# A change to a kernel

A Trainium2 kernel in raw Bass for eight cores. Each change is traced through the code before it is run; then its result is given, and at the end why.

## The inputs

From the reference program:

~~~python
D_MODEL = 1024
BATCH = 1
SEQ = 512
DEPTH = 1
MEM_LEN = 256
EPS = 1e-6
ROPE_THETA = 10000.0
HG_HEADS = 4
HG_DK = 128
HG_DV = 128
HG_WIDTH = HG_HEADS * HG_DK
HG_CHUNK = 64
DSA_HEADS = 8
DSA_Q_LORA = 256
DSA_KV_LORA = 128
DSA_NOPE = 64
DSA_ROPE = 32
DSA_VDIM = 64
DSA_WIDTH = DSA_HEADS * DSA_VDIM
IDX_HEADS = 8
IDX_DIM = 64
TOPK_MAX = 256
Q_BLOCK = 128
MEM_HEADS = 4
MEM_DH = 128
MEM_WIDTH = MEM_HEADS * MEM_DH
D_FF = 4 * D_MODEL
N_BRANCH = 3
IN_SPLITS = (HG_WIDTH, HG_WIDTH, HG_WIDTH, HG_WIDTH,
             DSA_Q_LORA, DSA_KV_LORA, DSA_ROPE, IDX_DIM, IDX_HEADS,
             MEM_WIDTH,
             N_BRANCH * D_MODEL)
IN_WIDTH = sum(IN_SPLITS)
kernel_name = 'hybrid_hgrn2_dsa_memxattn_block'
_drawn_inputs = setup_inputs
def setup_inputs(seed: int = 0) -> dict:
    key = jax.random.key(seed)
    ks = jax.random.split(key, 32)
    f32 = jnp.float32
    def nrm(k, shape, fan_in):
        return jax.random.normal(k, shape, f32) * fan_in ** -0.5
    def gain(k, shape):
        return 1.0 + 0.05 * jax.random.normal(k, shape, f32)
    L = DEPTH
    return {
        'x': jax.random.normal(ks[0], (BATCH, SEQ, D_MODEL), f32),
        'mem': jax.random.normal(ks[1], (BATCH, MEM_LEN, D_MODEL), f32),
        'attn_norm_w': gain(ks[2], (L, D_MODEL)),
        'w_in': nrm(ks[3], (L, D_MODEL, IN_WIDTH), D_MODEL),
        'hgrn_lower_bounds': 0.5 * jax.random.normal(ks[4], (L + 1, HG_WIDTH), f32),
        'hgrn_out_norm_w': gain(ks[5], (L, HG_WIDTH)),
        'dsa_q_norm_w': gain(ks[6], (L, DSA_Q_LORA)),
        'dsa_kv_norm_w': gain(ks[7], (L, DSA_KV_LORA)),
        'dsa_kidx_norm_w': gain(ks[8], (L, IDX_DIM)),
        'dsa_w_uq': nrm(ks[9], (L, DSA_Q_LORA, DSA_HEADS, DSA_NOPE), DSA_Q_LORA),
        'dsa_w_qr': nrm(ks[10], (L, DSA_Q_LORA, DSA_HEADS, DSA_ROPE), DSA_Q_LORA),
        'dsa_w_uk': nrm(ks[11], (L, DSA_HEADS, DSA_NOPE, DSA_KV_LORA), DSA_NOPE),
        'dsa_w_uv': nrm(ks[12], (L, DSA_HEADS, DSA_KV_LORA, DSA_VDIM), DSA_KV_LORA),
        'dsa_w_qidx': nrm(ks[13], (L, DSA_Q_LORA, IDX_HEADS, IDX_DIM), DSA_Q_LORA),
        'mem_norm_w': gain(ks[14], (L, D_MODEL)),
        'w_mem_kv': nrm(ks[15], (L, D_MODEL, 2 * MEM_WIDTH), D_MODEL),
        'w_br_hgrn': nrm(ks[16], (L, HG_WIDTH, D_MODEL), HG_WIDTH),
        'w_br_dsa': nrm(ks[17], (L, DSA_WIDTH, D_MODEL), DSA_WIDTH),
        'w_br_mem': nrm(ks[18], (L, MEM_WIDTH, D_MODEL), MEM_WIDTH),
        'w_out': nrm(ks[19], (L, D_MODEL, D_MODEL), D_MODEL),
        'mlp_norm_w': gain(ks[20], (L, D_MODEL)),
        'w_mlp_up': nrm(ks[21], (L, D_MODEL, D_FF), D_MODEL),
        'w_mlp_down': nrm(ks[22], (L, D_FF, D_MODEL), D_FF),
        'final_norm_w': gain(ks[23], (D_MODEL,)),
    }
def setup_inputs(seed=0):
    import zlib
    import numpy as np
    out = dict(_drawn_inputs(seed))
    spreads = {}
    factors = {'hgrn_out_norm_w': 15.557,
     'dsa_q_norm_w': 3.111,
     'dsa_kv_norm_w': 5.195,
     'dsa_kidx_norm_w': 3.577,
     'mem_norm_w': 8.0,
     'mlp_norm_w': 3.957}
    for name, (base, spread) in spreads.items():
        noise = np.random.default_rng([zlib.crc32(name.encode()), seed]).standard_normal(out[name].shape)
        drawn = base * np.exp(spread * noise) if base else spread * noise
        out[name] = __import__('jax').numpy.asarray(drawn.astype(out[name].dtype))
    for name, factor in factors.items():
        out[name] = (out[name] * factor).astype(out[name].dtype)
    return out
~~~

## The kernel

This version passes the check below. Parts that the changes do not touch are left out, as marked.

~~~python
from contextlib import ExitStack
import numpy as np
from concourse import mybir
CORES = 8
P = 128
D = 1024
T = 512
M = 256
Q = T // CORES
KT, TT, MT = D // P, T // P, M // P
EPS = 1e-6
H = 4
HP = H // 2
LEVELS = [32, 16, 8, 4, 2, 1]
NL = len(LEVELS)
DH = 8
JH = DH // 2
NOPE, ROPE, VD, LAT, QL, IDX = 64, 32, 64, 128, 256, 64
# ... lines 19 to 21 left out
SM = QL + DH + LAT + QK
# ... lines 23 to 26 left out
MEM_SCALE = P ** -0.5
NEG = -1.0e30
TAKEN = -3.0e38
GROUPS = 4
N = 512
V_ATTN, V_MEM, V_MLP, V_LB = 0, KT, 2 * KT, 3 * KT
V_Q, V_KV, V_HG = V_LB + 2 * H, V_LB + 2 * H + QL // P, V_LB + 2 * H + QL // P + 1
N_COLS = V_HG + H
N_PROJ = 2 * JH * (QK + NOPE)
UNIT = 2048
PE_ORDER = ([("hf", 0, 0), ("hf", 0, 1), ("sm", 0, 0), ("sm", 0, 1), ("gate", 2, 0), ("gate", 2, 1), ("ms",),
# ... lines 38 to 40 left out
            [("sc", j) for j in range(JH)] +
            [("mrs",), ("hv", 0, 0), ("gate", 0, 3), ("hqg", 0), ("hv", 0, 1), ("hqg", 1)] +
# ... lines 43 to 50 stand in the diff
             ("PT", 3), ("pv", 2), ("ocT",), ("pv", 3), ("br", 2), ("br", 1)] +
            [("out",), ("up", 0), ("hss",)] +
            [s for g in range(1, GROUPS) for s in (("up", g), ("uT", g - 1))] +
            [("down", 0), ("fin",), ("uT", GROUPS - 1)] + [("down", g) for g in range(1, GROUPS)] + [("yss",)])
UNITS_OF = {"sm": 1, "hf": 1, "proj": 2, "km": 1, "vm": 1, "mq": 2, "hqg": 1, "hv": 1, "gate": 1, "br": 2,
            "out": 4, "up": 4, "down": 4}
# ... lines 57 to 64 stand in the diff
BY_HALVES = (("br", 1), ("out",))
# ... lines 66 to 72 stand in the diff
SAME_BANK = {("rs",): ("ms",)}
def banks_of(step):
    name, at = step[0], step[1:]
    if name in SPREAD_OVER_TWO:
        return [(name, t) for t in range(SPREAD_OVER_TWO[name])] if not any(at) else []
    if step in WITHIN:
        return WITHIN[step]
    if step in BY_HALVES:
        return [step + (side,) for side in SIDES]
    if name in ("hf", "km"):
        return [(name, 2 * at[0] + at[1])]
    if name in IN_PARTS:
# ... lines 85 to 92 stand in the diff
    if name in SPREAD_OVER_TWO:
        return max(i for i, step in enumerate(PE_ORDER) if step[0] == name)
    if name in ("pv", "down"):
        return max(i for i, step in enumerate(PE_ORDER) if step[0] == name)
# ... lines 97 to 103 left out
    for at, step in enumerate(PE_ORDER):
        for n, key in enumerate(banks_of(step)):
# ... lines 106 to 112 left out
def last_bank(step):
    name, at = step[0], step[1:]
# ... lines 115 to 121 stand in the diff
        return (name, 2 * at[0] + 1)
    if name in IN_PARTS:
        return step[:-1] if at[-1] == PARTS - 1 else None
    return banks_of(step)[-1]
def unit_table():
    units, first, counted = [], {}, 0
    for step in PE_ORDER:
        if step[0] in IN_SIDES and step[2] == 1:
# ... lines 130 to 134 left out
        first[step] = len(units)
        count = UNITS_OF.get(step[0], 0)
# ... lines 137 to 142 stand in the diff
    return units, first
def last_step(step):
# ... lines 145 to 147 left out
    for n, (step, _, signal) in enumerate(units):
        if step[0] in ("hf", "km"):
            halves += [(n, 0, ("full", banks_of(step)[0])), (n, 1, signal)]
        elif step[0] in SPLIT:
# ... lines 152 to 154 left out
def hybrid_block(nc, x, xown, mem, stream, w_uk, wuv, const, rope_k, rope_q, levmask, mask, cols, rows, final_rows, out):
    f32, r32 = mybir.dt.float32, mybir.dt.float32r
    ALU, ACT, AX = mybir.AluOpType, mybir.ActivationFunctionType, mybir.AxisListType
    TURN = bank_turns()
    UNITS, FIRST = unit_table()
    HALVES = split_table(UNITS)
    top = [-(-nc.sbuf_base // 32) * 32]
    def region(size):
        at = top[0]
        top[0] += -(-size // 32) * 32
        return at
    def place(name, shape, at=None, dt=f32):
        size = int(np.prod(shape[1:])) * 4
        return nc.alloc_sbuf_tensor_at(name, shape, dt, offset=region(size) if at is None else at)
    RING_AT = [region(UNIT * 4) for _ in range(SLOTS)]
    HI_AT = region(UNIT * 4)
# ... lines 171 to 180 stand in the diff
    col = place("col", [P, N_COLS])
    stat = place("stat", [P, 192])
# ... lines 183 to 186 left out
    XS_AT = region(16384)
# ... lines 188 to 192 left out
    uT = place("uT", [P, GROUPS, N], XS_AT)
# ... lines 194 to 199 left out
    V_AT = region(8192)
    v = place("v", [P, TT, H * P], V_AT)
    w_hi += [place(f"w_hi{2 + n}", [P, UNIT // 2], V_AT + n * UNIT * 2, r32) for n in range(2)]
    MH_AT, ML_AT, KV_AT, FREE_AT = XH_AT, XH_AT + 8192, XL_AT, XL_AT + 8192
    mn_hi = place("mn_hi", [P, KT, M], MH_AT, r32)
    mn_lo = place("mn_lo", [P, KT, M], ML_AT, r32)
    lev = place("lev", [P, NL, H * Q], KV_AT)
# ... lines 207 to 220 left out
    mqT = place("mqT", [P, HP * P], TMP2_AT)
    oc = place("oc", [P, HP * P], TMP1_AT)
    ocT = place("ocT", [P, HP * P], TMP2_AT)
    QX_AT = region(6656)
    cq = place("cq", [Q, QL], QX_AT)
    qi = place("qi", [P, JH, IDX], QX_AT + 2560)
# ... lines 227 to 240 stand in the diff
    final_row = place("final_row", [Q + 1, N], RELU_AT + 2048)
    WORK_AT, BIAS_AT = region(2048), region(2048)
    work = place("work", [P, T], WORK_AT)
    res = place("res", [P, N], WORK_AT)
    x_rb = place("x_rb", [P, T], BIAS_AT)
    bias = place("bias", [P, T], BIAS_AT)
    obT = place("obT", [P, JH, Q], BIAS_AT)
    GLA_AT, HG_AT = region(8192), region(5120)
# ... lines 249 to 251 left out
    S = place("S", [P, H * P], GLA_AT)
    qT = place("qT", [P, H * Q], GLA_AT + 2048)
    qd = place("qd", [P, H * Q], GLA_AT + 3072)
# ... lines 255 to 261 stand in the diff
    hg = place("hg", [P, HP * P], HG_AT + 3072)
    oa = place("oa", [P, HP * P], HG_AT + 3072)
    oaT = place("oaT", [P, HP * P], HG_AT + 4096)
    h1 = place("h1", [P, N], HG_AT)
    hT = place("hT", [P, N], HG_AT + 2048)
    GATE_AT = region(6 * N * 4)
    junk_act = place("junk_act", [P, QL], GATE_AT)
    gate = {br: place(f"gate{br}", [P, N], GATE_AT + n * N * 4) for n, br in enumerate((2, 0, 1))}
    levk = place("levk", [P, NL, H * Q], GATE_AT + 6144)
    merged = place("merged", [P, N], GATE_AT + 6144)
    gated = place("gated", [P, N], GATE_AT + 8192)
    mgT = place("mgT", [P, N], GATE_AT + 10240)
    if top[0] > nc.sbuf_top:
        raise ValueError(f"{top[0] - nc.sbuf_top} bytes too many")
    after_vm = (("full", ("vm", MT - 1)), ("vm", 1, 1))
    extra = [(("full", ("hv", TT - 1)), FREE_AT, ("hv", 1, 1), None), (("mem", KT), MEM_AT, ("S",), None),
             (("full", ("kdT", TT - 1)), XS_AT, ("kdT", TT - 1), ("lg", 0)),
             (("full", ("S",)), XS_AT + 8192, ("S",), ("PT", 0)),
             (("full", ("o",)), V_AT, ("o",), None), (("full", ("o",)), GLA_AT, ("o",), None),
             (after_vm[0], MH_AT, after_vm[1], None), (after_vm[0], ML_AT, after_vm[1], None),
             (after_vm[0], HI_AT, after_vm[1], None), (("full", ("mO",)), KV_AT, ("mO",), None),
             (("full", ("pv",)), XS_AT + 8192, ("pv", JH - 1), None)]
    early = [(None, GATE_AT + 2 * N * 4, None, ("hv", 1, 1))]
    places = [(None, at, None, None) for at in RING_AT] + extra + early
    slots = [place(f"slot{n}", [P, UNIT], spot[1]) for n, spot in enumerate(places)]
# ... lines 287 to 290 left out
    slot_of, before = [], []
    for n, (step, _, signal) in enumerate(UNITS):
# ... lines 293 to 302 left out
    ident, fold = cst[:, 0:P], cst[:, P:2 * P]
    st = [0]
    def stats(n):
        st[0] += n
        return stat[:, st[0] - n:st[0]]
    one, tick = stats(1), stats(1)
# ... lines 309 to 313 left out
    o_ms, o_rs = stats(HP), stats(HP)
    newton = stats(12)
    lbx = stats(6 * H)
    c0, c1, c2, c3 = stats(H), stats(H), stats(H), stats(H)
    w_raw, w_idx = stats(DH), stats(JH)
    m_max, m_nb, m_sum, m_inv = stats(HP), stats(HP), stats(HP), stats(HP)
# ... lines 320 to 326 stand in the diff
    def half(h, per):
        return slice(Q * (h // per), Q * (h // per) + Q)
    ctx = ExitStack()
    with ctx:
        bank = [ctx.enter_context(nc.psum_tensor(f"bank{n}", [P, N], f32)) for n in range(BANKS)]
        def sem(name):
            return ctx.enter_context(nc.semaphore(name))
        bank_full = [sem(f"bank_full{n}") for n in range(BANKS)]
        bank_taken = [sem(f"bank_taken{n}") for n in range(BANKS)]
        slot_in = [sem(f"slot_in{s}") for s in range(len(slots))]
        unit_used, half_used, first_hi_made, first_lo_made, hi_made, sm_lo_made, split_done = (
            sem("unit_used"), sem("half_used"), sem("first_hi_made"), sem("first_lo_made"), sem("hi_made"),
            sem("sm_lo_made"), sem("split_done"))
# ... lines 340 to 347 stand in the diff
            sem("one_set"), sem("x_lo_made"), sem("x_squared"), sem("x_summed"), sem("x_rstd"))
        m_squared, m_added, m_summed, m_rstd, mn_lo_made = (
            sem("m_squared"), sem("m_added"), sem("m_summed"), sem("m_rstd"), sem("mn_lo_made"))
        lb_diff, lb_exp, lb_ready = sem("lb_diff"), sem("lb_exp"), sem("lb_ready")
        s_squared, s_mean, s_rstd = sem("s_squared"), sem("s_mean"), sem("s_rstd")
        lat_normed, keys_roped, cq_normed = sem("lat_normed"), sem("keys_roped"), sem("cq_normed")
        q_roped, relu_used = sem("q_roped"), sem("relu_used")
        f_ready, log_f_ready, summed, decayed, kd_ready = (
            sem("f_ready"), sem("log_f_ready"), sem("summed"), sem("decayed"), sem("kd_ready"))
        lev_diff, lev_exp, lev_ready, A_ready, qd_ready = (
            sem("lev_diff"), sem("lev_exp"), sem("lev_ready"), sem("A_ready"), sem("qd_ready"))
# ... lines 359 to 368 stand in the diff
        def taken(e, key):
            n, _, _, after = TURN[key]
            e.wait_ge(bank_taken[n], after)
# ... lines 372 to 386 left out
        def first_parts(k0, k1):
            cs = slice(k0 * 2 * P, k1 * 2 * P)
            return slots[slot_of[0]][:, cs], w_hi01[:, cs], w_lo[slot_of[0]][:, cs]
        def bank_of(key):
            return bank[TURN[key][0]]
        def take(instruction, key):
            instruction.then_inc(bank_taken[TURN[key][0]], 1)
        block = ctx.enter_context(nc.Block())
        @block.sync
        def _(sp):
            def load(n):
                s = slot_of[n]
                if before[n]:
# ... lines 400 to 406 stand in the diff
                if kind == "x":
                    sp.dma_start(xr[:, k0:k1, :],
                                 x[:, k0 * T:k1 * T].rearrange("p (k t) -> p k t", t=T)).then_inc(front_in[c], 16)
                else:
                    cs = slice(k0 * 2 * P, k1 * 2 * P)
                    sp.dma_start(slots[slot_of[0]][:, cs], stream[0][:, cs]).then_inc(front_in[c], 16)
            for n in range(1, len(UNITS)):
                step, at, _ = UNITS[n]
                if step == ("sm", 0, 0):
                    sp.dma_start(slots[slot_of[n]][:, 0:2 * SM], stream[n][:, 0:2 * SM]).then_inc(first_half_in, 16)
                if step == ("sm", 1, 0):
                    sp.dma_start(ident, const).then_inc(ident_in, 16)
                if at == 0 and step == ("proj",):
                    sp.dma_start(row[:], rows).then_inc(rows_in, 16)
                    sp.dma_start(rk[:], rope_k.rearrange("p (t c) -> p t c", t=TT)).then_inc(rows_in, 16)
                if step == ("gate", 0, 0):
# ... lines 423 to 440 stand in the diff
        def _(pool):
            count = [0]
            def link(instruction):
                count[0] += 1
                instruction.then_inc(pool_step, 1)
                pool.wait_ge(pool_step, count[0])
            halves_split = [3]
            def split(count):
                for n in range(halves_split[0], halves_split[0] + count):
                    whole, hi, lo = half_parts(n)
                    pool.wait_ge(hi_made, n - 1)
                    pool.tensor_tensor(lo, whole, hi.bitcast(f32), ALU.subtract).then_inc(split_done, 1)
                halves_split[0] += count
# ... lines 454 to 495 left out
        def _(pe):
            def free(key):
                n, _, before_, _ = TURN[key]
                if before_:
                    pe.wait_ge(bank_taken[n], before_)
            def filled(instruction, key):
                instruction.then_inc(bank_full[TURN[key][0]], 1)
            def weights(step, n):
                at = FIRST[step] + n
                pe.wait_ge(slot_in[slot_of[at]], 16 * turn_of[at])
                return slots[slot_of[at]]
# ... lines 507 to 512 left out
            def done_with(instruction, step, n):
                tell(instruction, UNITS[FIRST[step] + n][2])
# ... lines 515 to 526 left out
            def packed(step, key, lhs, width, at=0, ks=2, units=None, first=0, total=None, ready=(), ahead={}):
                units = UNITS_OF[step[0]] if units is None else units
                total = units * ks if total is None else total
                for n in range(units):
                    if n in ahead:
                        ahead[n]()
                    if n in ready:
                        taken(pe, ready[n])
                    w = weights(step, n)
                    for kk in range(ks):
                        kx = first + n * ks + kk
                        for side in range(2):
                            ws = (kk * 2 + side) * width
                            last = pe.matmul(bank_of(key)[side * Q:(side + 1) * Q, at:at + width], lhs(n * ks + kk),
                                             w[:, ws:ws + width], start=kx == 0, stop=kx == total - 1)
                    done_with(last, step, n)
# ... lines 543 to 567 left out
            def of_rows(tile, n):
                c, h = ROWS_OF_HALVES[n] % 4, ROWS_OF_HALVES[n] // 4
                return tile[:, c * P + h * Q:c * P + h * Q + Q]
# ... lines 571 to 593 left out
            for step in PE_ORDER:
# ... lines 595 to 749 left out
                elif name == "kdT":
# ... lines 751 to 764 stand in the diff
                        taken(pe, ("hv", t))
                    free(step)
                    for h in range(H):
                        hs = slice(h * P, (h + 1) * P)
# ... lines 769 to 771 left out
                    filled(last, step)
# ... lines 773 to 785 stand in the diff
                    pe.wait_ge(oa_ready, HP)
                    transposes(step, blocks(oa, HP))
                elif name == "br":
# ... lines 789 to 826 left out
                elif name == "up":
                    if at[0] == 0:
                        taken(pe, ("hT", "left"))
# ... lines 830 to 841 stand in the diff
                    free(step)
                    for side in range(2):
# ... lines 844 to 850 left out
                elif name == "down":
# ... lines 852 to 859 stand in the diff
            def link(instruction):
                count[0] += 1
                instruction.then_inc(act_step, 1)
                act.wait_ge(act_step, count[0])
            def copy(dst, key, src=None, scale=1.0):
                full(act, key)
                take(act.activation(dst, bank_of(key)[:] if src is None else src, ACT.Copy, scale=scale), key)
            def split(n):
                at, side, _ = HALVES[n]
                whole, hi, _ = half_parts(n)
                if n == 2:
                    act.wait_ge(first_half_in, 16)
                else:
# ... lines 873 to 878 stand in the diff
            act.wait_ge(lb_diff, 1)
            act.activation(lbx[:, 3 * H:5 * H], lbx[:, H:3 * H], ACT.Exp).then_inc(lb_exp, 1)
            act.wait_ge(first_in, 16)
            for c, (kind, k0, k1) in enumerate(FRONT):
# ... lines 883 to 886 left out
                else:
                    for kk in range(k0, k1):
                        act.activation(x_hi[:, kk, :], xr[:, kk, :], ACT.Copy,
                                       scale=col[:, V_ATTN + kk:V_ATTN + kk + 1]).then_inc(x_hi_made, 1)
# ... lines 891 to 967 left out
            act.activation(eb[:], bo[:], ACT.Exp).then_inc(decayed, 1)
            copy(m_rb[:], ("mrs",), bank_of(("mrs",))[:, 0:M])
# ... lines 970 to 994 stand in the diff
            split(15)
            full(act, ("o",))
            for j in range(HP):
                act.activation(tg[:, 0:P], bank_of(("o",))[:, j * P:(j + 1) * P], ACT.Square, scale=P ** -0.5,
                               accum_out=o_ms[:, j:j + 1]).then_inc(o_squared, 1)
                act.wait_ge(o_squared, j + 1)
            split(16)
            split(17)
            copy(mqT[:], ("mqT",), bank_of(("mqT",))[:, 0:HP * P])
# ... lines 1004 to 1041 left out
            for g in range(GROUPS):
                up_relu(g)
# ... lines 1044 to 1051 stand in the diff
            def link(instruction):
                count[0] += 1
                instruction.then_inc(dve_step, 1)
                dve.wait_ge(dve_step, count[0])
# ... lines 1056 to 1095 left out
            take(dve.tensor_scalar(x_ms, bank_of(("ms",))[:, 0:TT], 1.0 / D, EPS, ALU.mult, ALU.add), ("ms",))
# ... lines 1097 to 1169 left out
            dve.tensor_copy(b_last, b[:, :, T - 1]).then_inc(summed, 1)
            for j in range(JH):
                taken(dve, ("sc", j))
                if j == 0:
                    dve.tensor_scalar(work[:], relu[:, 0, :], w_idx[:, 0:1], None, ALU.mult).then_inc(relu_used, 1)
                else:
# ... lines 1176 to 1218 stand in the diff
                take(dve.tensor_tensor(kmT[:, h, :], bank_of(("km", h))[:, 0:M], m_rb[:], ALU.mult), ("km", h))
            dve.wait_ge(o_squared, HP)
            dve.tensor_scalar(o_ms, o_ms, EPS, None, ALU.add).then_inc(o_mean, 1)
            dve.wait_ge(o_rstd, 1)
            for j in range(HP):
                js = slice(j * P, (j + 1) * P)
                dve.scalar_tensor_tensor(oa[:, js], bank_of(("o",))[:, js], o_rs[:, j:j + 1], silu[:, js], ALU.mult,
                                         ALU.mult).then_inc(oa_ready, 1)
            dve.wait_ge(oa_ready, HP)
            take(dve.memset(newton[:, 0:1], 0.0), ("o",))
            weight = col[:, V_HG:V_HG + H].unsqueeze(2).to_broadcast([P, H, Q])
            full(dve, ("oaT",))
            take(dve.scalar_tensor_tensor(oaT[:].rearrange("p (h t) -> p h t", t=Q),
                                          bank_of(("oaT",))[:, 0:HP * P].rearrange("p (h t) -> p h t", t=Q), 0.5, weight,
                                          ALU.mult, ALU.mult), ("oaT",))
# ... lines 1234 to 1278 left out
            for n, side in enumerate(SIDES):
                key, cs = ("out", side), slice(n * N // 2, (n + 1) * N // 2)
# ... lines 1281 to 1287 left out
                                       bank_of(key)[:, 0:N // 2].rearrange("p (c t) -> p c t", t=Q), weight, ALU.mult), key)
            full(dve, ("hss",))
# ... lines 1290 to 1305 stand in the diff
    s, t = s[:Q], t[:, :Q]
    levmask = np.concatenate([(s // (2 * m) == t // (2 * m)) & (s % (2 * m) < m) & (t % (2 * m) >= m) for m in LEVELS]
                             + [s == t], axis=1).astype(np.float32)
    own = core * Q + np.arange(Q)
    place = np.concatenate([own, own[0] - (T - Q) + np.arange(T - Q)])
# ... lines 1311 to 1319 left out
        return np.concatenate(out, axis=1).astype(np.float32)
    rope_k = table(np.maximum(place, 0)).reshape(TT, P, QK).transpose(1, 0, 2).reshape(P, TT * QK)
    return const, levmask, mask, rope_k, table(np.concatenate([own, own]))
def weight_units(a):
    w_in, w_kv = a["w_in"][0], a["w_mem_kv"][0]
    hq, hf, hv, hg, sm = (n * H * P for n in range(5))
# ... lines 1326 to 1345 left out
    hqg = np.concatenate([w_in[:, c + s * hh:c + (s + 1) * hh] for s in range(2) for c in (hq, hg)], axis=1)
    br = {0: "w_br_hgrn", 1: "w_br_dsa", 2: "w_br_mem"}
    up, down = a["w_mlp_up"][0], a["w_mlp_down"][0]
    made = {}
    for step in PE_ORDER:
# ... lines 1351 to 1372 left out
            made[step] = by_rows(a[br[n]][0], 2)
        elif name == "out":
# ... lines 1375 to 1380 stand in the diff
    stream = np.zeros((len(units), P, UNIT), np.float32)
# ... lines 1382 to 1398 left out
    for core in range(CORES):
        const, levmask, mask, rope_k, rope_q = shape_constants(core)
        own = tokens[core * Q:(core + 1) * Q]
# ... lines 1402 to 1404 left out
        turned = x.T.reshape(KT, P, T).transpose(1, 0, 2).reshape(P, KT * T)
        packed = np.concatenate([own[:, 0:N], own[:, N:D]], axis=0)
# ... lines 1407 to 1423 left out
~~~

## The check

Each version is built for the chip and then run in the instruction-level simulator with its race detector on. The run must end, and the outputs must be finite and agree with the reference within bounds. A version can fail by a data race, a semaphore race, a deadlock, NaN or inf, wrong values, a read of memory that it has not written, or a refusal by the build. The simulator fills memory that was never written with NaN and refuses most reads of bytes that still belong to an earlier tile.

## Change 1, to the kernel above

~~~diff
--- before.py
+++ after.py
@@ -43,8 +43,7 @@
             [("kdT", t) for t in range(TT)] +
             [("hqg", 2), ("hv", 1, 0), ("hqg", 3), ("hv", 1, 1), ("qT",), ("gate", 1, 0), ("S",), ("gate", 1, 1),
              ("gate", 1, 2), ("mq",), ("gate", 1, 3)] +
-            [("lev", h) for h in range(H)] +
-            [("km", 0, 0), ("km", 0, 1), ("o",), ("km", 1, 0), ("km", 1, 1), ("mqT",), ("qa", 0), ("qa", 1),
+            [("km", 0, 0), ("km", 0, 1), ("lev", 0), ("lev", 1), ("km", 1, 0), ("o",), ("km", 1, 1), ("mqT",), ("qa", 0), ("qa", 1),
              ("vm", 0, 0), ("vm", 0, 1), ("oaT",), ("br", 0), ("vm", 1, 0), ("vm", 1, 1),
              ("mL",), ("lg", 0), ("lg", 1), ("mP",), ("lg", 2), ("lg", 3),
              ("PT", 0), ("mO",), ("PT", 1), ("pv", 0), ("PT", 2), ("pv", 1),
@@ -57,8 +56,8 @@
 WIDTH_OF = {"sm": KT // 2 * SM, "proj": N_PROJ}
 SPLIT = ("sm", "hf", "km", "vm", "hv")
 IN_SIDES = ("sm", "hf", "km", "vm", "hv")
-FRONT = (("w", 0, 4), ("x", 0, 2), ("x", 2, 4), ("w", 4, 8), ("x", 4, 6), ("x", 6, 8))
-HI_OF = (0, 1, 2, 3, 0, 1, 2, 3, 0, 1, 2, 0, 1, 0, 1, 0, 1, 0, 1, 0)
+FRONT = (("w", 0, 2), ("x", 0, 2), ("w", 2, 4), ("x", 2, 4), ("w", 4, 8), ("x", 4, 6), ("x", 6, 8))
+HI_OF = (0, 1, 2, 3, 0, 1, 2, 3, 0, 1, 2, 0, 1, 4, 0, 1, 0, 1, 0, 1)
 SPREAD_OVER_TWO = {"sm": TT, "vm": MT, "hv": TT}
 ROWS_OF_HALVES = (0, 1, 4, 5, 2, 3, 6, 7)
 SIDES = ("left", "right")
@@ -66,7 +65,8 @@
 WITHIN = {("br", 2): [("ob",), ("br", 2)], ("br", 1): [("br", 1, "left"), ("mgT", "left"), ("br", 1, "right")],
           ("out",): [("mgT", "right"), ("out", "left"), ("hT", "left"), ("out", "right")],
           ("up", 0): [("hT", "right"), ("up", 0)]}
-SLOTS = 8
+LAST = ("down", GROUPS - 1)
+SLOTS = 9
 BANKS = 8
 PARTS = 4
 IN_PARTS = ("gate", "hqg")
@@ -85,8 +85,10 @@
         return [step[:-1]] if at[-1] == 0 else []
     if name == "proj":
         return [("qir",), ("qn",)]
-    if name in ("pv", "down"):
+    if name == "pv":
         return [(name,)] if at[0] == 0 else []
+    if name == "down":
+        return [(name, side) for side in SIDES] if at[0] == 0 else []
     return [step]
 def filled_in(key, n):
     name = key[0]
@@ -115,7 +117,7 @@
     if name == "pv":
         return ("pv",) if at[0] == JH - 1 else None
     if name == "down":
-        return ("down",) if at[0] == GROUPS - 1 else None
+        return ("down", "right") if at[0] == GROUPS - 1 else None
     if name in SPREAD_OVER_TWO:
         return (name, SPREAD_OVER_TWO[name] - 1) if at[0] == 1 else None
     if name in ("hf", "km"):
@@ -137,6 +139,8 @@
         for n in range(count):
             if n == count - 1 and (last_bank(step) or step[0] in IN_SIDES):
                 units.append((step, n, ("full", last_bank(step))))
+            elif step == LAST and n == count // 2 - 1:
+                units.append((step, n, ("full", ("down", "left"))))
             else:
                 counted += 1
                 units.append((step, n, ("used", counted)))
@@ -171,10 +175,9 @@
     w_hi = [place(f"w_hi{n}", [P, UNIT // 2], HI_AT + n * UNIT * 2, r32) for n in range(2)]
     w_hi01 = place("w_hi01", [P, UNIT], HI_AT, r32)
     cst = place("cst", [P, 2 * P])
-    lmask = place("lmask", [Q, (NL + 1) * Q])
-    causal = place("causal", [P, T])
     RK_AT = region(JH * P * 4)
     rk = place("rk", [P, TT, QK], RK_AT)
+    lmask = place("lmask", [P, (NL + 1) * Q], RK_AT)
     qaT = place("qaT", [P, JH, P], RK_AT)
     rq = place("rq", [P, QK])
     row = place("row", [P, IDX])
@@ -227,14 +230,17 @@
     qr = place("qr", [P, JH, ROPE], QX_AT + 4096)
     qn = place("qn", [P, JH * NOPE], QX_AT + 5632)
     uk = place("uk", [P, DH // 2 * LAT], QX_AT)
+    v_odd = place("v_odd", [P, H // 2 * P], QX_AT + 2048)
     u = place("u", [P, 2, N], QX_AT)
     uv = place("uv", [P, DH * VD], QX_AT + 4096)
     XO_AT = region(N * 4)
     xo = place("xo", [P, N], XO_AT)
     xsum = place("xsum", [P, T], XO_AT)
+    causal = place("causal", [P, T], XO_AT)
     RELU_AT = region(4096)
     relu = place("relu", [P, 2, T], RELU_AT)
-    Am = place("Am", [Q, 2, (NL + 1) * Q], RELU_AT)
+    w_hi += [place("w_hi4", [P, UNIT // 2], RELU_AT, r32)]
+    Am = place("Am", [P, H // 2, (NL + 1) * Q], RELU_AT)
     mPT = place("mPT", [P, HP * M], RELU_AT)
     mP = place("mP", [P, HP, M], RELU_AT + 2048)
     olatT = place("olatT", [P, JH * P], RELU_AT)
@@ -255,7 +261,7 @@
     eb = place("eb", [P, H * Q], GLA_AT + 4096)
     bo = place("bo", [P, H * Q], GLA_AT + 5120)
     ko = place("ko", [P, H * Q], GLA_AT + 6144)
-    A = place("A", [Q, H, Q], GLA_AT + 7168)
+    A = place("A", [P, H // 2, Q], GLA_AT + 7168)
     hq = place("hq", [P, HP * P], HG_AT)
     tg = place("tg", [P, HP * P], HG_AT + 1024)
     silu = place("silu", [P, HP * P], HG_AT + 2048)
@@ -320,7 +326,7 @@
     m8 = stats(8)
     d_max, d_sum, d_inv = stats(JH), stats(JH), stats(JH)
     h_ss, h_ms, h_r2 = stats(1), stats(1), stats(1)
-    y_ss, y_ms, y_rs = stats(1), stats(1), stats(1)
+    y_ss, y_ms, y_rs = stats(2), stats(1), stats(1)
     def own(h):
         at = (h % HP) * P + (h // HP) * Q
         return slice(at, at + Q)
@@ -340,8 +346,8 @@
         x_hi_made, xq_made, mn_hi_made, own_scales_made, forget_made = (
             sem("x_hi_made"), sem("xq_made"), sem("mn_hi_made"), sem("own_scales_made"), sem("forget_made"))
         front_in = [sem(f"front_in{c}") for c in range(len(FRONT))]
-        first_half_in, mem_in, ident_in, first_in, rows_in, rq_in, masks_in, uk_in, uv_in, xo_in, final_in = (
-            sem("first_half_in"), sem("mem_in"), sem("ident_in"), sem("first_in"), sem("rows_in"), sem("rq_in"),
+        first_half_in, last_half_in, mem_in, ident_in, first_in, rows_in, rq_in, masks_in, uk_in, uv_in, xo_in, final_in = (
+            sem("first_half_in"), sem("last_half_in"), sem("mem_in"), sem("ident_in"), sem("first_in"), sem("rows_in"), sem("rq_in"),
             sem("masks_in"), sem("uk_in"), sem("uv_in"), sem("xo_in"), sem("final_in"))
         dve_step, act_step, pool_step = sem("dve_step"), sem("act_step"), sem("pool_step")
         one_set, x_lo_made, x_squared, x_summed, x_rstd = (
@@ -359,10 +365,11 @@
         o_squared, o_mean, o_rstd, oa_ready = sem("o_squared"), sem("o_mean"), sem("o_rstd"), sem("oa_ready")
         m_maxed, m_exped = sem("m_maxed"), sem("m_exped")
         d_maxed, d_exped, d_normed = sem("d_maxed"), sem("d_exped"), sem("d_normed")
-        merged_ready, h_squared, fold_made, causal_made = (
-            sem("merged_ready"), sem("h_squared"), sem("fold_made"), sem("causal_made"))
-        y_ready, y_squared, y_mean, y_rstd, res_ready, stored = (
-            sem("y_ready"), sem("y_squared"), sem("y_mean"), sem("y_rstd"), sem("res_ready"), sem("stored"))
+        merged_ready, h_squared, fold_made, causal_made, lmask_in, lmask_made, v_odd_made, bias_made = (
+            sem("merged_ready"), sem("h_squared"), sem("fold_made"), sem("causal_made"), sem("lmask_in"), sem("lmask_made"),
+            sem("v_odd_made"), sem("bias_made"))
+        weighed, y_squared, y_mean, y_rstd, res_ready, stored = (
+            sem("weighed"), sem("y_squared"), sem("y_mean"), sem("y_rstd"), sem("res_ready"), sem("stored"))
         def full(e, key):
             n, fills, _, _ = TURN[key]
             e.wait_ge(bank_full[n], fills)
@@ -400,7 +407,9 @@
                     used(sp, before[n])
                 step, _, _ = UNITS[n]
                 width = WIDTH_OF.get(step[0], UNIT)
-                at = width // 2 if step == ("sm", 0, 0) else 0
+                at = width // 2 if step == ("sm", 0, 0) or n == len(UNITS) - 1 else 0
+                if n == len(UNITS) - 1:
+                    sp.dma_start(slots[s][:, 0:at], stream[n][:, 0:at]).then_inc(last_half_in, 16)
                 sp.dma_start(slots[s][:, at:width], stream[n][:, at:width]).then_inc(slot_in[s], 16)
             sp.dma_start(col[:], cols).then_inc(first_in, 16)
             for c, (kind, k0, k1) in enumerate(FRONT):
@@ -423,18 +432,21 @@
                     sp.dma_start(memr[:], mem.rearrange("p (k m) -> p k m", k=KT)).then_inc(mem_in, 16)
                     sp.dma_start(rq[:], rope_q).then_inc(rq_in, 16)
                 if step == ("hv", 0, 0):
+                    full(sp, ("ms",))
                     sp.dma_start(causal[0:Q, :], mask).then_inc(masks_in, 16)
-                    sp.dma_start(lmask[:], levmask).then_inc(masks_in, 16)
                 if step == ("km", 0, 0):
                     full(sp, ("qnT",))
                     sp.dma_start(uk[:], w_uk).then_inc(uk_in, 16)
                     sp.dma_start(uv[:], wuv).then_inc(uv_in, 16)
+                    sp.dma_start(lmask[0:Q, :], levmask).then_inc(lmask_in, 16)
+                if at == 0 and step == ("out",):
+                    sp.wait_ge(bias_made, 1)
                     sp.dma_start(xo[:], xown).then_inc(xo_in, 16)
                 if at == 0 and step == ("down", 0):
                     full(sp, ("mP",))
                     sp.dma_start(final_row[0:Q + 1:Q, :], final_rows).then_inc(final_in, 16)
                 load(n)
-            sp.wait_ge(res_ready, 1)
+            sp.wait_ge(res_ready, 2)
             sp.dma_start(out, res[:]).then_inc(stored, 16)
             sp.wait_ge(stored, 16)
         @block.gpsimd
@@ -751,14 +763,15 @@
                     pe.wait_ge(kd_ready, H)
                     transposes(step, [b[:, h, at[0] * P:(at[0] + 1) * P] for h in range(H)])
                 elif name == "lev":
-                    h = at[0]
                     pe.wait_ge(lev_ready, 2)
                     free(step)
-                    for n in range(NL):
-                        pe.matmul(bank_of(step)[0:Q, n * Q:(n + 1) * Q], levk[:, n, own(h)], lev[:, n, own(h)],
-                                  start=True, stop=True)
-                    filled(pe.matmul(bank_of(step)[0:Q, NL * Q:(NL + 1) * Q], ko[:, own(h)], qT[:, own(h)],
-                                     start=True, stop=True), step)
+                    for n in range(NL + 1):
+                        for side in range(2):
+                            hs = own(2 * at[0] + side)
+                            l_part, r_part = (levk[:, n, hs], lev[:, n, hs]) if n < NL else (ko[:, hs], qT[:, hs])
+                            last = pe.matmul(bank_of(step)[side * Q:(side + 1) * Q, n * Q:(n + 1) * Q], l_part, r_part,
+                                             start=True, stop=True)
+                    filled(last, step)
                 elif name == "S":
                     for t in range(TT):
                         taken(pe, ("kdT", t))
@@ -773,13 +786,16 @@
                 elif name == "o":
                     taken(pe, ("S",))
                     pe.wait_ge(qd_ready, 1)
-                    pe.wait_ge(A_ready, H)
+                    pe.wait_ge(A_ready, H // 2)
+                    pe.wait_ge(v_odd_made, 1)
                     free(step)
+                    dst = [bank_of(step)[half(h, HP), h % HP * P:(h % HP + 1) * P] for h in range(H)]
+                    for h in range(H):
+                        rs_, ws = slice(h % 2 * Q, (h % 2 + 1) * Q), slice(h * P, (h + 1) * P)
+                        v_part = v_odd[rs_, h // 2 * P:(h // 2 + 1) * P] if h % 2 else v[rs_, 0, ws]
+                        pe.matmul(dst[h], A[rs_, h // 2, :], v_part, start=True, stop=False)
                     for j in range(HP):
-                        dst = {h: bank_of(step)[half(h, HP), j * P:(j + 1) * P] for h in (j, HP + j)}
-                        for h in dst:
-                            pe.matmul(dst[h], A[:, h, :], v[0:Q, 0, h * P:(h + 1) * P], start=True, stop=False)
-                        for h in dst:
+                        for h in (j, HP + j):
                             last = pe.matmul(dst[h], qd[:, own(h)], S[:, h * P:(h + 1) * P], start=False, stop=True)
                     filled(last, step)
                 elif name == "oaT":
@@ -830,12 +846,17 @@
                     free(step)
                     packed(step, step, lambda kk: of_rows(hT, kk), N, ready={2: ("hT", "right")},
                            ahead={} if at[0] else {1: lambda: h1_half(1)})
-                elif name in ("hss", "yss"):
+                elif name == "hss":
                     pe.wait_ge(fold_made, 2)
-                    pe.wait_ge(h_squared if name == "hss" else y_squared, 1)
+                    pe.wait_ge(h_squared, 1)
                     free(step)
-                    filled(pe.matmul(bank_of(step)[:, 0:1], fold, h_ss if name == "hss" else y_ss, start=True, stop=True),
-                           step)
+                    filled(pe.matmul(bank_of(step)[:, 0:1], fold, h_ss, start=True, stop=True), step)
+                elif name == "yss":
+                    free(step)
+                    for right in range(2):
+                        pe.wait_ge(y_squared, right + 1)
+                        last = pe.matmul(bank_of(step)[:, 0:1], fold, y_ss[:, right:right + 1], start=not right, stop=right == 1)
+                    filled(last, step)
                 elif name == "fin":
                     pe.wait_ge(one_set, 1)
                     pe.wait_ge(final_in, 16)
@@ -852,8 +873,33 @@
                     g = at[0]
                     taken(pe, ("uT", g))
                     if g == 0:
-                        free(("down",))
-                    packed(step, ("down",), lambda kk, g=g: of_rows(uT[:, g, :], kk), N, first=g * KT, total=GROUPS * KT)
+                        for side in SIDES:
+                            free(("down", side))
+                    hw = N // 2
+                    for n in range(UNITS_OF["down"]):
+                        if step == LAST:
+                            right, k0 = n // 2, n % 2 * 4
+                            key = ("down", SIDES[right])
+                            for kk in range(4):
+                                if n == UNITS_OF["down"] - 1 and kk < 2:
+                                    pe.wait_ge(last_half_in, 16)
+                                    w = slots[slot_of[FIRST[step] + n]]
+                                else:
+                                    w = weights(step, n)
+                                for side in range(2):
+                                    ws = (kk * 2 + side) * hw
+                                    last = pe.matmul(bank_of(key)[side * Q:(side + 1) * Q, 0:hw], of_rows(uT[:, g, :], k0 + kk),
+                                                     w[:, ws:ws + hw], start=False, stop=k0 + kk == KT - 1)
+                        else:
+                            w = weights(step, n)
+                            for kk in range(2):
+                                for right, key in enumerate(("down", side) for side in SIDES):
+                                    for side in range(2):
+                                        ws = (kk * 2 + side) * N + right * hw
+                                        last = pe.matmul(bank_of(key)[side * Q:(side + 1) * Q, 0:hw],
+                                                         of_rows(uT[:, g, :], 2 * n + kk), w[:, ws:ws + hw],
+                                                         start=g == 0 and n == 0 and kk == 0, stop=False)
+                        done_with(last, step, n)
         @block.scalar
         def _(act):
             count = [0]
@@ -873,6 +919,8 @@
                     act.wait_ge(slot_in[slot_of[at]], 16 * turn_of[at])
                 if hi_before(n) is not None:
                     used(act, HALVES[hi_before(n)][2])
+                elif HI_OF[n] == 4:
+                    act.wait_ge(relu_used, JH)
                 act.activation(hi, whole, ACT.Copy).then_inc(hi_made, 1)
             act.wait_ge(one_set, 1)
             link(act.activation(tick, one, ACT.Exp))
@@ -970,25 +1018,30 @@
             split(10)
             split(11)
             gate_tanh(0)
-            act.wait_ge(masks_in, 32)
+            act.wait_ge(masks_in, 16)
             act.activation(causal[Q:P, :], causal[0:Q, :], ACT.Copy).then_inc(causal_made, 1)
             for t in range(TT):
                 copy(kdT[:, t, :], ("kdT", t))
+            split(12)
             full(act, ("hqg",))
             link(act.activation(tg[:], bank_of(("hqg",))[:, HP * P:2 * HP * P], ACT.Tanh, scale=x_rh))
             link(act.activation(hg[:], bank_of(("hqg",))[:, HP * P:2 * HP * P], ACT.Copy, scale=x_rq))
             take(act.activation(hq[:], bank_of(("hqg",))[:, 0:HP * P], ACT.Copy, scale=x_rq), ("hqg",))
+            split(13)
             for t in range(TT):
                 copy(v[:, t, :], ("hv", t), scale=x_rs[:, t:t + 1])
             copy(qT[:], ("qT",), bank_of(("qT",))[:, 0:H * Q])
-            split(12)
-            copy(S[:], ("S",))
-            act.wait_ge(lev_diff, 1)
-            act.activation(lev[:], lev[:], ACT.Exp).then_inc(lev_exp, 1)
             for kk in range(KT):
                 act.activation(mn_hi[:, kk, :], memr[:, kk, :], ACT.Copy,
                                scale=col[:, V_MEM + kk:V_MEM + kk + 1]).then_inc(mn_hi_made, 1)
-            split(13)
+            copy(S[:], ("S",))
+            taken(act, ("hv", 0))
+            act.activation(v_odd[Q:P, :].rearrange("p (i c) -> p i c", c=P),
+                           v[0:Q, 0, :].rearrange("p (i s c) -> p i s c", s=2, c=P)[:, :, 1, :], ACT.Copy).then_inc(v_odd_made, 1)
+            act.wait_ge(lev_diff, 1)
+            act.activation(lev[:], lev[:], ACT.Exp).then_inc(lev_exp, 1)
+            act.wait_ge(lmask_in, 16)
+            act.activation(lmask[Q:P, :], lmask[0:Q, :], ACT.Copy).then_inc(lmask_made, 1)
             copy(mq[:], ("mq",), bank_of(("mq",))[:, 0:HP * P], scale=x_rq)
             gate_tanh(1)
             split(14)
@@ -1044,8 +1097,14 @@
                 if g:
                     up_square(g - 1)
             up_square(GROUPS - 1)
-            act.wait_ge(y_ready, 1)
-            act.activation(gated[:], h1[:], ACT.Square, scale=D ** -0.5, accum_out=y_ss).then_inc(y_squared, 1)
+            for right, side in enumerate(SIDES):
+                cs = slice(right * N // 2, (right + 1) * N // 2)
+                taken(act, ("down", side))
+                act.activation(gated[:, cs], h1[:, cs], ACT.Square, scale=D ** -0.5,
+                               accum_out=y_ss[:, right:right + 1]).then_inc(y_squared, 1)
+            act.wait_ge(y_rstd, 1)
+            act.wait_ge(weighed, 1)
+            act.activation(res[:, N // 2:N], res[:, N // 2:N], ACT.Copy, scale=y_rs).then_inc(res_ready, 1)
         @block.vector
         def _(dve):
             count = [0]
@@ -1176,43 +1235,43 @@
                     dve.scalar_tensor_tensor(work[:], relu[:, j % 2, :], w_idx[:, j:j + 1], work[:], ALU.mult,
                                              ALU.add).then_inc(relu_used, 1)
                 dve.wait_ge(relu_used, j + 1)
-            link(dve.tensor_copy(relu[0:Q, 0, :], work[Q:P, :]))
-            link(dve.tensor_tensor(work[0:Q, :], work[0:Q, :], relu[0:Q, 0, :], ALU.add))
-            dve.wait_ge(masks_in, 32)
+            link(dve.tensor_copy(bias[0:Q, :], work[Q:P, :]))
+            link(dve.tensor_tensor(work[0:Q, :], work[0:Q, :], bias[0:Q, :], ALU.add))
+            dve.wait_ge(masks_in, 16)
             link(dve.tensor_tensor(work[0:Q, :], work[0:Q, :], causal[0:Q, :], ALU.add))
             link(dve.tensor_copy(work[Q:P, :], work[0:Q, :]))
             for _ in range(ROUNDS):
                 link(dve.max(m8, work[:]))
                 link(dve.match_replace(work[:], m8, work[:], TAKEN))
-            link(dve.tensor_scalar(bias[:], work[:], TAKEN, NEG, ALU.not_equal, ALU.mult))
-            dve.wait_ge(causal_made, 1)
-            link(dve.tensor_tensor(bias[:], bias[:], causal[:], ALU.min))
-            taken(dve, ("hqg",))
-            link(dve.scalar_tensor_tensor(silu[:], tg[:], 1.0, hg[:], ALU.add, ALU.mult))
             full(dve, ("hv", TT - 1))
             for n, m in enumerate(LEVELS):
                 pairs = bo[:].rearrange("p (n m) -> p n m", m=2 * m)
                 ref = pairs[:, :, m - 1:m].to_broadcast([P, H * Q // (2 * m), 2 * m])
                 link(dve.tensor_tensor(lev[:, n, :].rearrange("p (n m) -> p n m", m=2 * m), pairs, ref, ALU.subtract))
             dve.scalar_tensor_tensor(lev[:], lev[:], -1.0, lev[:], ALU.mult, ALU.min).then_inc(lev_diff, 1)
-            taken(dve, ("qT",))
-            dve.wait_ge(decayed, 1)
-            dve.tensor_tensor(qd[:], qT[:], eb[:], ALU.mult).then_inc(qd_ready, 1)
-            dve.wait_ge(lev_exp, 1)
-            spread = lambda tile: tile[:].unsqueeze(1).to_broadcast([P, NL, H * Q])
-            dve.tensor_tensor(levk[:], lev[:], spread(ko), ALU.mult).then_inc(lev_ready, 1)
-            dve.wait_ge(lev_ready, 1)
-            dve.tensor_tensor(lev[:], lev[:], spread(qT), ALU.mult).then_inc(lev_ready, 1)
+            link(dve.tensor_scalar(bias[:], work[:], TAKEN, NEG, ALU.not_equal, ALU.mult))
+            dve.wait_ge(causal_made, 1)
+            dve.tensor_tensor(bias[:], bias[:], causal[:], ALU.min).then_inc(bias_made, 1)
             for kk in range(KT):
                 dve.wait_ge(mn_hi_made, kk + 1)
                 dve.scalar_tensor_tensor(mn_lo[:, kk, :], memr[:, kk, :], col[:, V_MEM + kk:V_MEM + kk + 1],
                                          mn_hi[:, kk, :].bitcast(f32), ALU.mult, ALU.subtract).then_inc(mn_lo_made, 1)
-            for h in range(H):
-                full(dve, ("lev", h))
-                take(dve.tensor_tensor(Am[:, h % 2, :], bank_of(("lev", h))[0:Q, 0:(NL + 1) * Q], lmask[:], ALU.mult),
-                     ("lev", h))
-                taken(dve, ("lev", h))
-                dve.tensor_reduce(A[:, h, :], Am[:, h % 2, :].rearrange("p (n t) -> p t n", t=Q), axis=AX.X,
+            dve.wait_ge(lev_exp, 1)
+            spread = lambda tile: tile[:].unsqueeze(1).to_broadcast([P, NL, H * Q])
+            dve.tensor_tensor(levk[:], lev[:], spread(ko), ALU.mult).then_inc(lev_ready, 1)
+            taken(dve, ("qT",))
+            dve.wait_ge(lev_ready, 1)
+            dve.tensor_tensor(lev[:], lev[:], spread(qT), ALU.mult).then_inc(lev_ready, 1)
+            dve.wait_ge(decayed, 1)
+            dve.tensor_tensor(qd[:], qT[:], eb[:], ALU.mult).then_inc(qd_ready, 1)
+            taken(dve, ("hqg",))
+            link(dve.scalar_tensor_tensor(silu[:], tg[:], 1.0, hg[:], ALU.add, ALU.mult))
+            dve.wait_ge(lmask_made, 1)
+            for p in range(H // 2):
+                full(dve, ("lev", p))
+                take(dve.tensor_tensor(Am[:, p, :], bank_of(("lev", p))[:, 0:(NL + 1) * Q], lmask[:], ALU.mult), ("lev", p))
+                taken(dve, ("lev", p))
+                dve.tensor_reduce(A[:, p, :], Am[:, p, :].rearrange("p (n t) -> p t n", t=Q), axis=AX.X,
                                   op=ALU.add).then_inc(A_ready, 1)
             for h in range(H):
                 full(dve, ("km", h))
@@ -1290,16 +1349,20 @@
             take(dve.tensor_scalar(h_ms, bank_of(("hss",))[:, 0:1], EPS, None, ALU.add), ("hss",))
             taken(dve, ("hss",))
             link(dve.reciprocal(h_r2, h_ms))
-            full(dve, ("down",))
-            take(dve.scalar_tensor_tensor(h1[:], bank_of(("down",))[:], h_r2, h1[:], ALU.mult, ALU.add), ("down",))
-            taken(dve, ("down",))
-            dve.memset(newton[:, 0:1], 0.0).then_inc(y_ready, 1)
             full(dve, ("fin",))
-            link(dve.tensor_tensor(res[:], h1[:], bank_of(("fin",))[:], ALU.mult))
+            for right, side in enumerate(SIDES):
+                key, cs = ("down", side), slice(right * N // 2, (right + 1) * N // 2)
+                full(dve, key)
+                take(dve.scalar_tensor_tensor(h1[:, cs], bank_of(key)[:, 0:N // 2], h_r2, h1[:, cs], ALU.mult, ALU.add), key)
+                taken(dve, key)
+                last = dve.tensor_tensor(res[:, cs], h1[:, cs], bank_of(("fin",))[:, cs], ALU.mult)
+                if not right:
+                    link(last)
+            last.then_inc(weighed, 1)
             full(dve, ("yss",))
             dve.tensor_scalar(y_ms, bank_of(("yss",))[:, 0:1], EPS, None, ALU.add).then_inc(y_mean, 1)
             dve.wait_ge(y_rstd, 1)
-            dve.tensor_scalar(res[:], res[:], y_rs, None, ALU.mult).then_inc(res_ready, 1)
+            dve.tensor_scalar(res[:, 0:N // 2], res[:, 0:N // 2], y_rs, None, ALU.mult).then_inc(res_ready, 1)
 def shape_constants(core):
     s, t = np.arange(P)[:, None], np.arange(P)[None, :]
     const = (s == t).astype(np.float32)
@@ -1375,6 +1438,10 @@
             made[step] = by_rows_of_halves(a["w_out"][0])
         elif name == "up":
             made[step] = by_rows_of_halves(up[:, n * D:(n + 1) * D])
+        elif step == LAST:
+            turned = down[n * D:(n + 1) * D].reshape(KT, P, D)[list(ROWS_OF_HALVES)].reshape(2, 4, P, 2, 2, N // 2)
+            made[step] = [turned[k0, :, :, :, right].transpose(1, 0, 2, 3).reshape(P, UNIT)
+                          for right in range(2) for k0 in range(2)]
         elif name == "down":
             made[step] = by_rows_of_halves(down[n * D:(n + 1) * D])
     units = [w for step in PE_ORDER if step in made for w in made[step]]
~~~

### Trace

1. Hunks in order.
- PE order: `lev` becomes two steps placed between `km` steps, and `o` moves before `("km", 1, 1)`.
- `FRONT` has seven pieces, and `HI_OF` uses a fifth hi buffer at index 13.
- `LAST`, nine ring slots, and `down` in two banks, with `banks_of`, `last_bank` and `unit_table` following.
- `lmask` moves onto `RK_AT`, and `causal` moves onto `XO_AT`.
- `v_odd` is new at `QX_AT + 2048`, `w_hi4` at `RELU_AT`, and `Am` and `A` take 128 partitions.
- `y_ss` has two columns. The new semaphores are `last_half_in`, `lmask_in`, `lmask_made`, `v_odd_made`, `bias_made` and `weighed`.
- SP: a split last load, and moved mask and `xo` loads.
- PE: `lev`, `o`, `yss` and `down` are rewritten.
- ACT: splits 12 and 13 and `mn_hi` move earlier; there are copies to upper partitions, and the tail works by halves.
- DVE: bias, lev and silu are reordered, with pairs in the lev loop and a tail by halves.
- Host: `LAST` is packed by output halves.

2. Hi buffers. Is index 13 safe at `RELU_AT`? `HI_OF` still has 20 entries. Buffer 4 occurs once, so `hi_before(13)` should be None and the branch `act.wait_ge(relu_used, JH)` runs. The next writer of relu was `link(dve.tensor_copy(relu[0:Q, 0, :], work[Q:P, :]))`, and it now goes to `bias`. `Am` is 2 x 448 x 4 = 3584 bytes there. It is written after `full(dve, ("lev", 0))`, and PE issues both `("km", 0, ...)` steps before `("lev", 0)`. Matmuls complete in program order, so the hi half has been read.

3. `lmask` is 448 x 4 = 1792 bytes in a 2048-byte region. The load follows `full(sp, ("qnT",))`. The readers of `rk` are left out, so that side stays open. Towards `qaT`, the `qa` steps come after `o`, and `o` waits for `A_ready` at 2. Both products have read `lmask` by then. The upper rows come from ACT under `lmask_in` 16, and DVE waits for `lmask_made`.

4. `causal` over `xsum` waits for `full(sp, ("ms",))`. Whether `rs` also reads `xsum` stands in left-out lines. Later, `xo` overwrites `causal` only after `bias_made`, which the last reader on DVE increments. The ACT read is covered by `causal_made`, which DVE waited on.

5. `v_odd` occupies bytes 2048 to 3072 of `QX_AT`; `uk` ends at 2048 and `uv` starts at 4096. The rearrange takes s=1, i=0 and 1, which are heads 1 and 3. The copy waits for `taken(act, ("hv", 0))`, and PE waits for `v_odd_made`. PE reads only rows 64 to 127, the written ones.

6. `lev` pairs. At p=0, side 0 is head 0 in partitions 0:64, and side 1 is head 1 in 64:128. For n=6 the pair is `ko`, `qT`. Each matmul has `start=True, stop=True`, and nothing accumulates later. A second start clears bits, not data, so DVE reads 448 valid columns. `A[rs_, h // 2, :]` then finds head h at rows (h%2)*64.

7. `o`. `half(h, HP)` is `Q * (h // 2)`, and the columns are `h % 2 * P`.
- h=0: partitions 0:64, columns 0:128.
- h=1: partitions 0:64, columns 128:256.
- h=2: partitions 64:128, columns 0:128.
- h=3: partitions 64:128, columns 128:256.

All four go to one bank. Is each group still open when another starts there? The first loop runs `pe.matmul(dst[h], A[rs_, h // 2, :], v_part, start=True, stop=False)` for h = 0, 1, 2, 3. The Trainium skill's page "PSUM — Partial Sum Buffer" says that a first-of-group matmul clears the written bits of the whole 2 KiB bank on every quadrant it touches.
- h=0 sets the bits of columns 0:128 on quadrants 0 and 1.
- h=1 clears both quadrants, then sets only columns 128:256.
- h=2 sets columns 0:128 on quadrants 2 and 3.
- h=3 clears those and sets 128:256.

8. The second loop runs j=0, h=0: `pe.matmul(dst[h], qd..., S..., start=False, stop=True)`. The bits of columns 0:128 on partitions 0:64 are clear, so the product overwrites and A·v of head 0 is gone. h=2 at j=0 loses its part the same way. At j=1, heads 1 and 3 find their bits set and add properly. The removed code finished both matmuls of `(j, HP + j)` before the next j started, and that pair lies in different quadrants. The new order breaks this with finite numbers.

9. The same loop has another hazard. h=0 reads operand rows 0:64 and h=1 rows 64:128, so these are different row tiles writing one bank and the same quadrants. The same page reports that such writes raise a collision on silicon. Two TensorE instructions stand in queue order, with no semaphore between them. Whether the simulator reports such a pair cannot be read from the code, so it ranks as possible.

10. `down`. For g=0, n=0, kk=0, each of the two banks gets a start on partitions 0:64 and on 64:128, which are separate quadrants. Everything later has `start=False`, so there is no clash as in `o`. In `LAST`, n=0,1 serve left and n=2,3 right. Unit 1 signals `("full", ("down", "left"))`, and unit 3 signals right through `last_bank`. For the last unit, kk=0,1 read columns 0 to 1023, exactly the `last_half_in` part; kk=2,3 wait for `slot_in`. The host reshape gives [k0, c, p, side, right, n], which matches `(kk * 2 + side) * hw`.

11. Tail. `yss` starts on column 0 of `y_ss` and adds column 1, each behind `y_squared`. `weighed` follows the right half, and ACT scales only that half after `y_rstd`. DVE scales the left, and the first half's write is linked. `res_ready` reaches 2, which SP awaits.

12. Order across engines. PE `km` needs `mn_lo`, which DVE makes before it waits on `lev_exp`. ACT makes `mn_hi` before its `lev_diff` wait, and `lev_diff` precedes the DVE `mn_hi_made` waits. No cycle shows there. Bank turns and slot waits for the early splits 12 and 13 are left out.

13. The damage reaches the output. `o` is squared into `o_ms`, normalised, multiplied by the gain scaled by 15.557, and sent through `br` 0. Two of four heads lack the term from the core's own 64 tokens, which is not a rounding-size loss. The fault in step 8 happens on every schedule, while the row-tile collision is only possible. The forecast is a run that ends with finite values too far from the reference.

Verdict before the run: it gives wrong values (chance of passing: 6 in 100).

### Result

The version failed with a data race.

~~~text
PsumBankConflict: PSUM bank conflict (core 0): PE WRITE(bank1) and the earlier PE WRITE(bank1) both use PSUM bank 1, partitions 0-31, and nothing orders them: the earlier instruction is PE instruction #546 and engine PE is only synchronized with PE instructions through #521. PSUM collision: two Tensor Engine matmuls from different row tiles (stationary operands at SBUF partitions 0 and 64, tiling mode 64x64) write the same PSUM bank quadrant (partitions 0-63 and 0-63) without ordering. The PE array runs different row tiles of one tiling mode concurrently; on trn2 this is NRT error 1004 (PSUM_COLLISION) at 4 or more fp32 columns per matmul and silently wrong sums at 1-2 columns.
Prior Instruction I-1117 :  PE Matmult wait:S[bank_taken1]>=7 out=[dt.float32@bank1_set:[[512, 64], [1, 128]]] in=[dt.float32@v_73_set:[[2048, 64], [1, 128]], dt.float32@A_127_set:[[128, 64], [1, 64]]] start_tensor_calc=True stop_tensor_calc=False tile_size=(64, 64) tile_position=(0, 0) 
Current Instruction I-1118 :  PE Matmult out=[dt.float32@bank1_set+128:[[512, 64], [1, 128]]] in=[dt.float32@v_odd_100_set+16384:[[256, 64], [1, 128]], dt.float32@A_127_set+8192:[[128, 64], [1, 64]]] start_tensor_calc=True stop_tensor_calc=False tile_size=(64, 64) tile_position=(64, 0) 
~~~

## Trying a fix

Step 9 found it: I-1117 is head 0 at row tile 0, I-1118 head 1 at row tile 64, both on bank1, partitions 0-63, unordered. Step 8's cleared bits come from the same loop. A repair must finish heads 0 and 2, then signal before heads 1 and 3.

~~~diff
--- before.py
+++ after.py
@@ -364,4 +364,5 @@
             sem("lev_diff"), sem("lev_exp"), sem("lev_ready"), sem("A_ready"), sem("qd_ready"))
         o_squared, o_mean, o_rstd, oa_ready = sem("o_squared"), sem("o_mean"), sem("o_rstd"), sem("oa_ready")
+        o_even_done = sem("o_even_done")
         m_maxed, m_exped = sem("m_maxed"), sem("m_exped")
         d_maxed, d_exped, d_normed = sem("d_maxed"), sem("d_exped"), sem("d_normed")
@@ -791,9 +792,12 @@
                     free(step)
                     dst = [bank_of(step)[half(h, HP), h % HP * P:(h % HP + 1) * P] for h in range(H)]
-                    for h in range(H):
-                        rs_, ws = slice(h % 2 * Q, (h % 2 + 1) * Q), slice(h * P, (h + 1) * P)
-                        v_part = v_odd[rs_, h // 2 * P:(h // 2 + 1) * P] if h % 2 else v[rs_, 0, ws]
-                        pe.matmul(dst[h], A[rs_, h // 2, :], v_part, start=True, stop=False)
                     for j in range(HP):
+                        if j:
+                            last.then_inc(o_even_done, 1)
+                            pe.wait_ge(o_even_done, 1)
+                        for h in (j, HP + j):
+                            rs_, ws = slice(h % 2 * Q, (h % 2 + 1) * Q), slice(h * P, (h + 1) * P)
+                            v_part = v_odd[rs_, h // 2 * P:(h // 2 + 1) * P] if h % 2 else v[rs_, 0, ws]
+                            pe.matmul(dst[h], A[rs_, h // 2, :], v_part, start=True, stop=False)
                         for h in (j, HP + j):
                             last = pe.matmul(dst[h], qd[:, own(h)], S[:, h * P:(h + 1) * P], start=False, stop=True)
~~~

Heads 0 and 2 share row tile 0 and write different quadrants; both sums close before the wait, and heads 1 and 3 start after it. Neither a row-tile clash nor a cleared open sum remains. The new semaphore counts once, on a matmul that needs nothing later. The risk is a conflict between the odd heads' 64-row and 128-row matmuls, or a later overlay fault that the first stop hid. A pass is more likely than not. Chance of passing: 70 in 100.

The patched version passed the check.

The run confirms that, with the wait on `o_even_done`, the detector finds no race and the values are within bounds; the patched version was not run on a chip. The patch cures both the row-tile clash and the cleared sums. The regrouping and the wait were not tested separately. The try says that a repair must signal between the two pairs of heads. That is one repair, not the only one: reading every head's `A` product from one row tile, as the old code did, would also remove the row-tile clash. The patch gives up issuing the four `A` products in a row: PE now holds heads 1 and 3 until heads 0 and 2 are complete.

## Why change 1 failed

The rule comes from the Trainium skill's page "PSUM — Partial Sum Buffer" and from the message: different row tiles of one tiling mode may not write the same bank and quadrant without ordering. Before the change, `A[:, h, :]` and `v[0:Q, 0, ...]` started at partition 0 for every head, which kept all the `A` products in one row tile.

On a chip the two matmuls can run at the same time and collide. The page measured error 1004 for such writes at 4 or more columns, and these have 128. This kernel on a chip: not run.

The trace in hindsight. Step 9 held the real cause but went wrong in its ranking, "so it ranks as possible"; its sentence that the two instructions stand in queue order with no semaphore between them is true. Its stated reason was that the simulator's report could not be read from the code, but the page it cited says that software must synchronise different row tiles, so queue order alone does not make the pair safe. The pair is unordered on every schedule. The clash also comes at the h=0 to h=1 step, before the second loop whose overwrite step 8 describes, so it is met first. Step 13 repeated the wrong ranking, so its forecast of a run that ends with finite values, and the verdict of wrong values, named the wrong kind of failure.

Steps 7 and 8 describe a genuine second fault under the page's rule: heads 0 and 2 lose A·v. Its effect was not seen in a run, because the check stopped earlier. The patched version does not have it, since heads 0 and 2 are complete before heads 1 and 3 start. What step 8 says of the removed code, its loop order and the separate quadrants of each pair, is true; it leaves out the other protection, the single row tile at partition 0. Step 1 misstates one move: `o` already stood before `("km", 1, 1)`, and the change moves it from before `("km", 1, 0)` to after it.

To carry over. When a change moves some matmul operands from partitions 0:64 to 64:128, tabulate row tile, tiling mode, bank and output quadrants for each matmul. Two different row tiles of one tiling mode on one bank and quadrant, with no ordering between them beyond queue order, are a collision even where their columns are disjoint.
